# Output layer of the Hyena filter MLP: two row-tiled matmuls on a hidden state duplicated over both partition halves

A Trainium2 kernel in raw Bass, reviewed for correctness before it was run.

## The reference

~~~python
import math
import jax, jax.numpy as jnp
from jax import lax
import numpy as np
D_MODEL = 1024
BATCH = 1
SEQ = 1024
DEPTH = 1
DEC_BATCH = 1
DEC_SEQ = 256
PAST_LEN = 128
N_ATT_HEADS = 4
ATT_HEAD_DIM = 64
ATT_V_DIM = 2 * ATT_HEAD_DIM
ROT_DIM = ATT_HEAD_DIM // 4
ROPE_THETA = 500000.0
Q_BLOCK = 128
ATT_QK_W = N_ATT_HEADS * 2 * ATT_HEAD_DIM
ATT_V_W = N_ATT_HEADS * ATT_V_DIM
HY_WIDTH = 512
FILTER_EMB = 33
FILTER_HIDDEN = 64
DECAY_TARGET = 1e-2
FAST_DECAY_PCT = 0.3
SLOW_DECAY_PCT = 1.5
N_BRANCH = 2
IN_W = 2 * ATT_QK_W + ATT_V_W + 3 * HY_WIDTH + N_BRANCH * D_MODEL
N_MEM = 256
X_HEADS = 4
X_HEAD_DIM = D_MODEL // X_HEADS
N_EXPERTS = 16
EC_CAPACITY_FACTOR = 2
EXPERT_FF = 1024
EPS = 1e-6
kernel_name = "hybrid_diffattn_hyena_ec_encoder"
F32 = jnp.float32
def rmsnorm(x, g):
    xf = x.astype(F32)
    y = xf * lax.rsqrt(jnp.mean(xf * xf, axis=-1, keepdims=True) + EPS)
    return (y * g.astype(F32)).astype(x.dtype)
def rope_partial(t, pos):
    inv = ROPE_THETA ** (-jnp.arange(0, ROT_DIM, 2, dtype=F32) / ROT_DIM)
    ang = pos[:, None] * inv[None, :]
    cos = jnp.cos(ang)[:, None, None, :]
    sin = jnp.sin(ang)[:, None, None, :]
    tr = t[..., :ROT_DIM].astype(F32)
    t1, t2 = tr[..., :ROT_DIM // 2], tr[..., ROT_DIM // 2:]
    rot = jnp.concatenate([t1 * cos - t2 * sin, t1 * sin + t2 * cos], axis=-1)
    return jnp.concatenate([rot.astype(t.dtype), t[..., ROT_DIM:]], axis=-1)
def diff_attention(q, k, v, lam):
    B, L, H, _, dh = q.shape
    nb = L // Q_BLOCK
    qb = q.reshape(B, nb, Q_BLOCK, H, 2, dh).transpose(1, 0, 2, 3, 4, 5)
    scale = dh ** -0.5
    def block(qi):
        s = jnp.einsum('bqhcd,bkhcd->bhcqk', qi, k).astype(F32) * scale
        p = jax.nn.softmax(s, axis=-1)
        w = p[:, :, 0] - lam * p[:, :, 1]
        return jnp.einsum('bhqk,bkhe->bqhe', w.astype(v.dtype), v)
    o = lax.map(block, qb)
    return o.transpose(1, 0, 2, 3, 4).reshape(B, L, H, v.shape[-1])
def short_conv(u, w, b):
    up = jnp.pad(u, ((0, 0), (1, 1), (0, 0)))
    return up[:, :-2] * w[0] + up[:, 1:-1] * w[1] + up[:, 2:] * w[2] + b
def hyena_filter(L, w1, b1, w2, b2, w3, freq):
    t = jnp.linspace(0.0, 1.0, L, dtype=F32)[:, None]
    bands = (FILTER_EMB - 1) // 2
    wpos = 2.0 * math.pi * jnp.arange(L, dtype=F32)[:, None] / L
    f = jnp.linspace(1e-4, bands - 1, bands, dtype=F32)[None, :]
    z = jnp.concatenate([t, jnp.cos(f * wpos), -jnp.sin(f * wpos)], axis=-1)
    fr = freq.astype(F32)
    h = jnp.sin(fr * (z @ w1.astype(F32) + b1.astype(F32)))
    h = jnp.sin(fr * (h @ w2.astype(F32) + b2.astype(F32)))
    h = (h @ w3.astype(F32)).reshape(L, 2, HY_WIDTH)
    max_decay = math.log(DECAY_TARGET) / FAST_DECAY_PCT
    min_decay = math.log(DECAY_TARGET) / SLOW_DECAY_PCT
    deltas = jnp.abs(jnp.linspace(min_decay, max_decay, HY_WIDTH, dtype=F32))
    h = h * jnp.exp(-t[:, :, None] * deltas)
    kern = jnp.concatenate([h[:, 0], jnp.zeros((1, HY_WIDTH), F32), h[1:, 1][::-1]], axis=0)
    return kern / jnp.sum(jnp.abs(kern), axis=0, keepdims=True)
def long_conv(z, kern, bias):
    L = z.shape[1]
    zf32 = z.astype(F32)
    zf = jnp.fft.rfft(zf32, n=2 * L, axis=1)
    kf = jnp.fft.rfft(kern, n=2 * L, axis=0)
    y = jnp.fft.irfft(zf * kf[None], n=2 * L, axis=1)[:, :L]
    return (y + zf32 * bias.astype(F32)).astype(z.dtype)
def cross_attention(h, mem, wq, wkv, wo):
    B, L, _ = h.shape
    M = mem.shape[1]
    q = (h @ wq).reshape(B, L, X_HEADS, X_HEAD_DIM)
    kv = (mem @ wkv).reshape(B, M, 2, X_HEADS, X_HEAD_DIM)
    s = jnp.einsum('bqhd,bkhd->bhqk', q, kv[:, :, 0]).astype(F32) * (X_HEAD_DIM ** -0.5)
    p = jax.nn.softmax(s, axis=-1)
    o = jnp.einsum('bhqk,bkhd->bqhd', p.astype(h.dtype), kv[:, :, 1]).reshape(B, L, D_MODEL)
    return o @ wo
def expert_choice_ffn(h, w_router, w_gate, w_up, w_down):
    B, L, D = h.shape
    T = B * L
    xt = h.reshape(T, D)
    cap = EC_CAPACITY_FACTOR * T // N_EXPERTS
    aff = jax.nn.softmax((xt @ w_router).astype(F32), axis=-1)
    g, idx = lax.top_k(aff.T, cap)
    xe = xt[idx]
    he = jax.nn.silu(jnp.einsum('ecd,edf->ecf', xe, w_gate)) * jnp.einsum('ecd,edf->ecf', xe, w_up)
    ye = jnp.einsum('ecf,efd->ecd', he, w_down) * g[..., None].astype(h.dtype)
    y = jnp.zeros((T, D), h.dtype).at[idx.reshape(-1)].add(ye.reshape(-1, D))
    return y.reshape(B, L, D)
def encoder_layer(x, mem, P, l):
    B, L, _ = x.shape
    pos = jnp.arange(L, dtype=F32)
    u = rmsnorm(x, P['norm_mix'][l])
    proj = u @ P['w_in'][l]
    o1 = ATT_QK_W
    o2 = o1 + ATT_QK_W
    o3 = o2 + ATT_V_W
    o4 = o3 + 3 * HY_WIDTH
    q, k, v, hy, gates = jnp.split(proj, [o1, o2, o3, o4], axis=-1)
    q = rope_partial(q.reshape(B, L, N_ATT_HEADS, 2, ATT_HEAD_DIM), pos)
    k = rope_partial(k.reshape(B, L, N_ATT_HEADS, 2, ATT_HEAD_DIM), pos)
    v = v.reshape(B, L, N_ATT_HEADS, ATT_V_DIM)
    lam_init = 0.8 - 0.6 * math.exp(-0.3 * l)
    lam = (jnp.exp(jnp.sum(P['lambda_q1'][l].astype(F32) * P['lambda_k1'][l].astype(F32)))
           - jnp.exp(jnp.sum(P['lambda_q2'][l].astype(F32) * P['lambda_k2'][l].astype(F32)))
           + lam_init)
    a = diff_attention(q, k, v, lam)
    a = rmsnorm(a, P['subln'][l]) * (1.0 - lam_init)
    a = a.reshape(B, L, ATT_V_W) @ P['w_br_attn'][l]
    hy = short_conv(hy, P['hy_conv_w'][l], P['hy_conv_b'][l])
    x0, x1, hv = jnp.split(hy, 3, axis=-1)
    kern = hyena_filter(L, P['filt_w1'][l], P['filt_b1'][l], P['filt_w2'][l],
                        P['filt_b2'][l], P['filt_w3'][l], P['filt_freq'][l])
    hz = long_conv(hv * x1, kern, P['filt_bias'][l]) * x0
    hz = hz @ P['w_br_hyena'][l]
    g = jax.nn.sigmoid(gates.astype(F32)).astype(x.dtype).reshape(B, L, N_BRANCH, D_MODEL)
    x = x + (g[:, :, 0] * a + g[:, :, 1] * hz) @ P['w_out'][l]
    x = x + cross_attention(rmsnorm(x, P['norm_x'][l]), rmsnorm(mem, P['norm_mem'][l]),
                            P['w_xq'][l], P['w_xkv'][l], P['w_xo'][l])
    x = x + expert_choice_ffn(rmsnorm(x, P['norm_ffn'][l]), P['w_router'][l],
                              P['w_exp_gate'][l], P['w_exp_up'][l], P['w_exp_down'][l])
    return x
def run_trunk(x, mem, P, norm_final):
    for l in range(DEPTH):
        x = encoder_layer(x, mem, P, l)
    return rmsnorm(x, norm_final)
def setup_inputs(seed: int = 0) -> dict:
    key = jax.random.key(seed)
    ks = iter(jax.random.split(key, 40))
    def nrm(shape, scale):
        return jax.random.normal(next(ks), shape, F32) * scale
    def gain(shape):
        return 1.0 + nrm(shape, 0.02)
    Dl = DEPTH
    D = D_MODEL
    return {
        'x_prompt': nrm((BATCH, SEQ, D), 1.0),
        'x_sample': nrm((DEC_BATCH, DEC_SEQ, D), 1.0),
        'mem_prompt': nrm((BATCH, N_MEM, D), 1.0),
        'mem_sample': nrm((DEC_BATCH, N_MEM, D), 1.0),
        'norm_mix': gain((Dl, D)),
        'w_in': nrm((Dl, D, IN_W), D ** -0.5),
        'lambda_q1': nrm((Dl, ATT_HEAD_DIM), 0.1),
        'lambda_k1': nrm((Dl, ATT_HEAD_DIM), 0.1),
        'lambda_q2': nrm((Dl, ATT_HEAD_DIM), 0.1),
        'lambda_k2': nrm((Dl, ATT_HEAD_DIM), 0.1),
        'subln': gain((Dl, ATT_V_DIM)),
        'w_br_attn': nrm((Dl, ATT_V_W, D), ATT_V_W ** -0.5),
        'hy_conv_w': nrm((Dl, 3, 3 * HY_WIDTH), 3 ** -0.5),
        'hy_conv_b': nrm((Dl, 3 * HY_WIDTH), 0.02),
        'filt_w1': nrm((Dl, FILTER_EMB, FILTER_HIDDEN), FILTER_EMB ** -0.5),
        'filt_b1': nrm((Dl, FILTER_HIDDEN), 0.1),
        'filt_w2': nrm((Dl, FILTER_HIDDEN, FILTER_HIDDEN), FILTER_HIDDEN ** -0.5),
        'filt_b2': nrm((Dl, FILTER_HIDDEN), 0.1),
        'filt_w3': nrm((Dl, FILTER_HIDDEN, 2 * HY_WIDTH), FILTER_HIDDEN ** -0.5),
        'filt_freq': gain((Dl, FILTER_HIDDEN)),
        'filt_bias': nrm((Dl, HY_WIDTH), 1.0),
        'w_br_hyena': nrm((Dl, HY_WIDTH, D), HY_WIDTH ** -0.5),
        'w_out': nrm((Dl, D, D), D ** -0.5),
        'norm_x': gain((Dl, D)),
        'norm_mem': gain((Dl, D)),
        'w_xq': nrm((Dl, D, D), D ** -0.5),
        'w_xkv': nrm((Dl, D, 2 * D), D ** -0.5),
        'w_xo': nrm((Dl, D, D), D ** -0.5),
        'norm_ffn': gain((Dl, D)),
        'w_router': nrm((Dl, D, N_EXPERTS), D ** -0.5),
        'w_exp_gate': nrm((Dl, N_EXPERTS, D, EXPERT_FF), D ** -0.5),
        'w_exp_up': nrm((Dl, N_EXPERTS, D, EXPERT_FF), D ** -0.5),
        'w_exp_down': nrm((Dl, N_EXPERTS, EXPERT_FF, D), EXPERT_FF ** -0.5),
        'norm_final': gain((D,)),
    }
def reference(x_prompt, x_sample, mem_prompt, mem_sample, norm_mix, w_in, lambda_q1, lambda_k1,
              lambda_q2, lambda_k2, subln, w_br_attn, hy_conv_w, hy_conv_b, filt_w1, filt_b1,
              filt_w2, filt_b2, filt_w3, filt_freq, filt_bias, w_br_hyena, w_out, norm_x, norm_mem,
              w_xq, w_xkv, w_xo, norm_ffn, w_router, w_exp_gate, w_exp_up, w_exp_down, norm_final):
    P = dict(norm_mix=norm_mix, w_in=w_in, lambda_q1=lambda_q1, lambda_k1=lambda_k1,
             lambda_q2=lambda_q2, lambda_k2=lambda_k2, subln=subln, w_br_attn=w_br_attn,
             hy_conv_w=hy_conv_w, hy_conv_b=hy_conv_b, filt_w1=filt_w1, filt_b1=filt_b1,
             filt_w2=filt_w2, filt_b2=filt_b2, filt_w3=filt_w3, filt_freq=filt_freq,
             filt_bias=filt_bias, w_br_hyena=w_br_hyena, w_out=w_out, norm_x=norm_x,
             norm_mem=norm_mem, w_xq=w_xq, w_xkv=w_xkv, w_xo=w_xo, norm_ffn=norm_ffn,
             w_router=w_router, w_exp_gate=w_exp_gate, w_exp_up=w_exp_up, w_exp_down=w_exp_down)
    y_prompt = run_trunk(x_prompt, mem_prompt, P, norm_final)
    y_sample = run_trunk(x_sample, mem_sample, P, norm_final)
    return (y_prompt, y_sample)
_drawn_inputs = setup_inputs
def setup_inputs(seed=0):
    import zlib
    import numpy as np
    out = dict(_drawn_inputs(seed))
    spreads = {}
    factors = {'lambda_q1': 3.806,
     'lambda_k2': 8.0,
     'subln': 4.708,
     'hy_conv_b': 2.698,
     'filt_b1': 7.639,
     'filt_b2': 5.995,
     'filt_freq': 8.0,
     'norm_x': 8.0,
     'norm_mem': 8.0,
     'norm_ffn': 3.974,
     'norm_final': 2.837}
    for name, (base, spread) in spreads.items():
        noise = np.random.default_rng([zlib.crc32(name.encode()), seed]).standard_normal(out[name].shape)
        drawn = base * np.exp(spread * noise) if base else spread * noise
        out[name] = __import__('jax').numpy.asarray(drawn.astype(out[name].dtype))
    for name, factor in factors.items():
        out[name] = (out[name] * factor).astype(out[name].dtype)
    return out
~~~

## The kernel before

This version passed the check below.

Parts that the change does not touch are left out, as marked.

~~~python
from contextlib import ExitStack
import numpy as np
import concourse.bass as bass
from concourse import mybir
F32 = mybir.dt.float32
U32 = mybir.dt.uint32
BF16 = mybir.dt.bfloat16
ACT = mybir.ActivationFunctionType
ALU = mybir.AluOpType
AX = mybir.AxisListType
P = 128
D = 1024
KD = D // P
LP, LS = 1024, 256
T = LP + LS
NTP, NTS = LP // P, LS // P
NT = NTP + NTS
CHUNKS = [(0, 512), (512, 512), (1024, 256)]
HEADS, DH, DV = 4, 64, 128
ROT = DH // 4
HY = 512
HG = HY // P
EMB, FH = 33, 64
COL_K, COL_V, COL_HY = 512, 1024, 1536
COL_GA, COL_GB = 3072, 4096
NMEM = 256
XH, XD = 4, 256
NE, FF = 16, 1024
CP, CS = 2 * LP // NE, 2 * LS // NE
CE = CP + CS
EPS = 1e-6
LAM_INIT = 0.2
PI_LOW = 3.1415925
INV_2PI = float(np.float32(1 / (2 * np.pi)))
TWO_PI_A = 6.28125
TWO_PI_B = float(2 * np.pi - 6.28125)
ROUND = 12582912.0
V_MIX, V_X, V_MEM, V_FFN = 0, 8, 16, 24
V_CW, V_CB, V_FB, V_SUB, V_FREQ, V_B1, V_B2 = 32, 68, 80, 84, 85, 86, 87
NV = 88
def shape_tables():
# ... lines 42 to 47 left out
    lo, hi = np.log(1e-2) / 1.5, np.log(1e-2) / 0.3
    deltas = np.abs(np.linspace(lo, hi, HY).astype(f))
    for n in (LP, LS):
        t = np.linspace(0.0, 1.0, n).astype(f)
# ... lines 52 to 57 left out
    feat = np.ascontiguousarray(np.concatenate(feats).T)
    decay = np.ascontiguousarray(np.concatenate(decays).reshape(NT, P, HY).transpose(1, 0, 2))
    def angles(n, k, t, fn):
        return fn(np.pi * ((t[:, None] * (2 * k + 1)[None, :]) % (4 * n)) / (2 * n))
    def rows(m):
        kinds, n, w = m.shape
        return np.ascontiguousarray(m.reshape(kinds, n // P, P, w).transpose(2, 0, 1, 3).astype(f))
# ... lines 65 to 78 left out
    return {
        "feat": feat, "decay": decay,
        "fwd_e": rows(te), "fwd_o": rows(to), "fwd_s": rows(ts),
        "inv_e": rows(te.transpose(0, 2, 1)[back] / LP), "inv_o": rows(to.transpose(0, 2, 1) / LP),
        "inv_s": rows(ts.transpose(0, 2, 1)[back] / LS),
        "rope_cos": cos, "rope_sin": sin, "ident": np.eye(P, dtype=f), "reverse": np.eye(P, dtype=f)[::-1],
    }
# ... lines 86 to 101 left out
SEMS = """dve_step vec_zero vec_in vec_tr rev_in feat_in decay_in fwd_in inv_in
mlp_mm mlp_used arg_ready sin_ready h_mm h_dve tap_abs taps_sum sums_ready h_pool norm_mm invn_ready
dft_mm dft_act dft_dve dft_kept dft_pool x_in_0 x_in_1 x_in_2 x_in_3 x_in_4 norm_act xn_ready xn_tr ut_ready
hy_in_0 hy_in_1 hy_in_2 hy_mm raw_ready pad_zero  conv_done z_ready z_tr zt_ready
# ... lines 106 to 116 left out
def encoder_kernel(nc, a, out_p, out_s):
# ... lines 118 to 121 left out
    acc = nc.dram_tensor("residual_rows", [T, D], F32, kind="Internal").ap()
    hn = nc.dram_tensor("normed_rows", [T, D], F32, kind="Internal").ap()
    hn_quarters = hn.rearrange("t (j n) -> (t j) n", j=4)
    acc_quarters = acc.rearrange("t (j n) -> (t j) n", j=4)
    with ExitStack() as ctx:
        sem = {n: ctx.enter_context(nc.semaphore(n)) for n in SEMS}
        arena = ctx.enter_context(nc.sbuf_tensor("arena", [P, 204 * 256], F32))
        PS = ctx.enter_context(nc.psum_tensor("banks", [P, 8, 512], F32))
# ... lines 130 to 137 left out
        def small(name, shape, dt=F32):
            return ctx.enter_context(nc.sbuf_tensor(name, shape, dt))
# ... lines 140 to 154 left out
        UT = at(0, KD, T)
        XS = at(80, NT, D)
        XN = [at(194 + 4 * i, D) for i in range(2)]
        SQJ = at(202, D // 2).bitcast(BF16)
        FEAT, H1, ARG, RND, H2 = at(60, T), at(65, T), at(70, T), at(75, T), at(140, T)
        W3F, W1F, W2F, VROW = at(145, 2 * HY), at(149, P), at(149.5, P), at(150, P)
        SF, DF = at(80, NT, HY), at(100, NT, HY)
        DEC = at(120, NT, HY)
        TAP, HAB, HACC = at(188, 2, 2, HY), at(196, 2, HY), at(200, 2, HY)
        Z = at(40, HG, T)
        ZT = at(60, NT, HY)
        HYW = [at(154 + 4 * i, KD, P) for i in range(3)] + [at(120, KD, P), at(124, KD, P)]
        RAW, CX, CH = [at(166, LP + LS + 4), at(171.25, LP + LS + 4)], at(176.5, T), at(182, T)
        RAW0, CX0 = at(68, LP + LS + 4), at(73.25, T)
        FWE, FWO, FWDS = at(120, 4, 2, 256), at(128, 2, 4, 512), at(144, 4, P)
        HALF = at(146, 4, HY)
        KSP, KSS = at(154, 4, 4 * HY), at(80, 4, HY)
        FOLD = at(186, 2, 2, HY)
        AB, T0, T1 = at(194, 4, HY), [at(182, HY), at(92, HY)], at(202, HY)
        TE = [at(194, 2, HY)] * 4 + [at(178, 2, HY)] * 2 + [at(88, 2, HY)] * 4
        INVE, INVO, INVS = at(94, 4, 2, 256), at(102, 2, 4, 512), at(118, 4, P)
        V, AO, AT = at(80, NT, HY), at(60, NT, HY), at(120, HEADS, T)
        WV, COS, SIN = at(120, KD, HY), at(136, LP), at(140, LP)
        VD1, VD2, VD4, VD3 = at(194, 4, 256), at(198, 4, 256), at(184, 4, 256), WV[:, 0:4, 256:512]
        VROWS = [[at(60 + 8 * b + 2 * j, 4, P) for j in range(4)] for b in range(2)]
        VKEPT = [at(188 + j, 256) for j in range(3)]
        PP = [[at(120 + 8 * i + 4 * c, LP) for c in range(2)] for i in range(2)]
        WT = [at(144 + 4 * i, KD, P) for i in range(2)]
        WQK = [(at(kb, KD, P), at(kb + 4, KD, P)) for kb in (144, 160, 110, 160)]
        QKRAW, RT = [at(168, T), at(173, T)], at(178, T)
        QK = [[at(100 + 5 * i, T) for i in range(2)], [at(184 + 5 * i, T) for i in range(2)]]
        LAMV = at(152, 4, DH)
        SQ = at(182, DV)
        MT = at(60, KD, T)
        HT2 = T // 2
        GN = HT2 // 2
        UD1, UD2, UD4 = at(194, 4, HT2), at(110, 4, HT2), at(100, 4, HT2)
        UD3 = UT[:, 0:4, HT2:T]
        MGW = [(at(o, HG, P), at(o + 2, HG, P), at(o + 4, KD, P), at(o + 8, KD, P)) for o in (152, 170)]
        MGS = [(at(o + 12, 4, P), at(o + 14, 4, P), MGW[b][3][:, 0:4, :], at(o + 16, 4, P)) for b, o in enumerate((152, 170))]
        SG = [at(140, 2, T)] * (KD - 1) + [at(156, 2, T)]
        KEPT = [at(188 + 1.25 * i, GN) for i in range(3)]
        WO = [at(0, KD, 512), at(16, KD, 512)]
        WD1, WD2, WD4, WD3 = at(32, 4, 512), at(100, 4, 512), at(108, 4, 512), WO[1][:, 0:4, :]
        ROWS = [[at(176 + 6 * b + 2 * i, 4, P) for i in range(3)] for b in range(2)]
        WKEPT = [at(188 + 2 * i, 512) for i in range(3)]
        X = at(120, NT, D)
        MEMT, MS = at(40, KD, 2 * NMEM), at(160, 4, D)
        U2T = MT
        XKW = [at(kb, KD, P) for kb in (160, 56, 168, 172, 168, 172, 168, 172)]
        XQW = [(at(o, KD, P), at(o + 4, KD, P)) for o in (168, 182)]
        XQS = [(at(o, 4, P), at(o + 2, 4, P), XQW[b][1][:, 0:4, :], at(o2, 4, P)) for b, o, o2 in ((0, 176, 180), (1, 190, 114))]
        QD1, QD4 = at(194, 4, HT2), at(104, 4, HT2)
        QD2, QD3 = [at(kb, HT2) for kb in (160, 162.5, 165, 117.5)], U2T[:, 0:4, HT2:T]
        QKEPT = [at(56 + 1.25 * i, GN) for i in range(3)]
        QX, KX = at(0, KD, T), at(100, KD, 2 * NMEM)
        WXV, VM = [at(176, KD, 512), at(60, KD, 512)], at(160, 4, D)
        XP, PT = [at(176 + 4 * i, XH, NMEM) for i in range(2)], [at(184 + 4 * i, 2 * XH, P) for i in range(2)]
        OT = QX
        WXO = [at(76, KD, 512), at(40, KD, 512)]
        XD1, XD2, XD4, XD3 = at(60, 4, 512), at(68, 4, 512), at(92, 4, 512), [at(kb, 512) for kb in (58, 116, 118, 192)]
        XROWS = [[at(100 + 6 * b + 2 * i, 4, P) for i in range(3)] for b in range(2)]
        XKEPT = [at(kb, 512) for kb in (56, 112, 114)]
        HT = OT
        PARTS = at(191, 2 * P)
        LG, AFP, AFS = at(176, NT, NE), at(177, LP // 2)[0:2 * NE], at(179, LS)[0:NE]
        VALP, IDXP = at(180, CP)[0:2 * NE], at(180.5, CP)[0:2 * NE].bitcast(U32)
        VALS, IDXS = at(181, CS)[0:NE], at(181.25, CS)[0:NE].bitcast(U32)
        SLOT_P = at(182, CP)[0:2 * NE]
        SLOT_I, SLOT_V = at(184, CS + P)[0:NE], at(186, CS + P)[0:NE]
        RM = at(188, 2, 16)
        SORTED = at(189, 2, 2 * NE)
        FIRST = at(190, 3, NE)
        WG, WU = [at(120, KD, 512), at(0, KD, 512)], [at(136, KD, 512), at(16, KD, 512)]
        WD = [at(32, KD, 512), at(48, KD, 512)]
        XE, XEQ = at(100, D), at(104, 256)
        XET, HE = at(108, KD, CE), at(113, KD, CE)
        SL = at(152, 2, CE)
        YP, YS = at(156, D), at(160, 256)
        GROW = at(162, D)
        FIN_AT = [64, 72, 80, 88, 166]
        FIN = [at(FIN_AT[t // 2] + 4 * (t % 2), D) for t in range(NT)]
        LASTP, LASTQ, GQ, SAMEROW = at(174, D), at(178, 256), at(179, 256), at(180, P)
        LSUM = at(181, 8)
# ... lines 239 to 247 left out
        BESIDE = {(1, 0): [("layer", 0), ("layer", 1)], (1, 1): [("layer", 2)], (3, 0): [("turn", 0)],
# ... lines 249 to 255 left out
        DFT_KIND, DFT_INPUT = [0, 1, 0, 1, 2, 3, 4, 4, 2, 3], [0, 0, 1, 1, 0, 0, 0, 1, 1, 1]
        DFT_STEPS = [4, 8, 4, 40, 4, 8, 4, 20, 4, 40]
        DFT_READ = [4, 8, 4, 4, 4, 8, 4, 4, 4, 4]
        DFT_ALL = sum(DFT_STEPS)
        DFT_COPIED = [0, 2, 4, 6, 7, 8]
        def dft_read(q):
            return sum(DFT_STEPS[:q]) + DFT_READ[q]
        DFT_KEPT_READ = sum(DFT_STEPS[:3]) + 4 + 20
        def spectrum(tile, kind):
            return KSP[:, tile, kind * HY:(kind + 1) * HY] if tile < 4 else KSS[:, kind, :]
        N_MEM, N_FFN = NT + 4, 2 * NT + 4
        def n_x(t):
            return NT + t if t < 4 else NT + 4 + t
        tiles = [slice(t * P, (t + 1) * P) for t in range(NT)]
        def keys(i):
            return (0, LP) if i < NTP else (LP, LS)
        QUERY_TILES = list(range(NT))
        def query_tile(u):
            return QUERY_TILES[u % NT]
        W_HEAD = 2 * NTP + NTS
        UNITS = HEADS * NT
        XORDER = list(range(NTP, NT)) + list(range(NTP))
        XPAIRS = NTP // 2
# ... lines 279 to 297 left out
        QK_JOBS = [[(0, 0)], [(1, 0)], [(1, 1)], [(0, 1)], [(0, 2), (1, 2)]]
        SPAN = 2 * len(QK_JOBS)
# ... lines 300 to 304 left out
        GATES = 2 * KD
# ... lines 306 to 311 left out
        FIRST_DONE = {(0, G1): 1, (0, G2): 2, (0, G6): 3, (0, G5): 4, (0, G7): 5, (1, G1): 6, (1, G2): 7, (1, G6): 8, (1, G5): 9,
# ... lines 313 to 315 left out
        FIRST_SUMS = [(1, 3, 4), (2, 5, 6)]
# ... lines 317 to 320 left out
        PAIRS = NT // 2
# ... lines 322 to 326 left out
        VALUE_SUMS = 4 + 4 * PAIRS
        def gate_cols(n):
            return slice(GN * n, GN * (n + 1)), slice(HT2 + GN * n, HT2 + GN * (n + 1))
        QGROUPS = KD
        GATES_MM, GATES_EACH, LOADS_MERGE = 7 * GATES, 3 * GATES, 64 * (KD // 2)
# ... lines 332 to 336 left out
            return 2 * B + 2 if B < KD - 2 else GATES
        HALF_TURN = [(i + ROT // 2 if i < ROT // 2 else i - ROT // 2) if i < ROT else i for i in range(32)]
        block = ctx.enter_context(nc.Block())
        @block.sync
        def _(sp):
            sp.dma_start(ident[:, :], a["ident"]).then_inc(sem["vec_in"], 16)
            def x_load(i):
                x = a["x_prompt"] if 2 * i < NTP else a["x_sample"]
                r = 2 * i * P - (0 if 2 * i < NTP else LP)
                sp.dma_start(XS[:, 2 * i:2 * i + 2, :], x[0][r:r + 2 * P, :].rearrange("(t p) d -> p t d", p=P)
                             ).then_inc(sem[f"x_in_{i}"], 16)
            x_load(0)
            sp.wait_ge(sem["vec_zero"], 1)
            for row, v, r in ((V_MIX, a["norm_mix"], 8), (V_X, a["norm_x"], 8), (V_MEM, a["norm_mem"], 8),
                              (V_FFN, a["norm_ffn"], 8), (V_CB, a["hy_conv_b"], 12), (V_FB, a["filt_bias"], 4),
                              (V_SUB, a["subln"], 1)):
                sp.dma_start(VROW[row:row + r, :], v[0].rearrange("(r c) -> r c", c=P)).then_inc(sem["vec_in"], 16)
            sp.dma_start(VROW[V_CW:V_CW + 36, :], a["hy_conv_w"][0].rearrange("k (r c) -> (k r) c", c=P)).then_inc(sem["vec_in"], 16)
            for row, v in ((V_FREQ, a["filt_freq"]), (V_B1, a["filt_b1"]), (V_B2, a["filt_b2"])):
                sp.dma_start(VROW[row:row + 1, 0:FH], v).then_inc(sem["vec_in"], 16)
            x_load(1)
            def hyena_load(b):
                c0 = COL_HY + HY * (1 + b % 2) + P * (b // 2)
                sp.dma_start(HYW[b % 3], blocked(w_in, c0, P)).then_inc(sem[f"hy_in_{b % 3}"], 16)
            hyena_load(0)
            for i in range(2, NT // 2):
                x_load(i)
            sp.wait_ge(sem["pad_zero"], 1)
            sp.dma_start(FEAT[0:EMB, :], a["feat"]).then_inc(sem["feat_in"], 16)
            sp.dma_start(W1F[0:EMB, 0:FH], a["filt_w1"][0]).then_inc(sem["feat_in"], 16)
            sp.dma_start(W2F[0:FH, 0:FH], a["filt_w2"][0]).then_inc(sem["feat_in"], 16)
            sp.dma_start(W3F[0:FH, :], a["filt_w3"][0]).then_inc(sem["feat_in"], 16)
            hyena_load(1)
            hyena_load(2)
            sp.dma_start(DEC, a["decay"]).then_inc(sem["decay_in"], 16)
            sp.dma_start(mirror[:, :], a["reverse"]).then_inc(sem["rev_in"], 16)
            sp.dma_start(rw[:, :, 0:NE], blocked(a["w_router"][0], 0, NE)).then_inc(sem["rev_in"], 16)
            for b in range(3, 2 * HG):
                sp.wait_ge(sem["hy_mm"], 3 * (b - 2))
                hyena_load(b)
            sp.wait_ge(sem["h_mm"], NT)
            sp.wait_ge(sem["h_dve"], taps_at(NT - 1)[1])
            sp.dma_start(FWE, a["fwd_e"]).then_inc(sem["fwd_in"], 16)
            sp.dma_start(FWO, a["fwd_o"]).then_inc(sem["fwd_in"], 16)
            sp.dma_start(FWDS, a["fwd_s"].rearrange("p a b c -> p (a b) c")).then_inc(sem["fwd_in"], 16)
            def factor_load(g):
                if g >= 2:
                    sp.wait_ge(sem["hy_mm"], 3 * (2 * HG + g - 1))
                sp.dma_start(HYW[3 + g % 2], blocked(w_in, COL_HY + P * g, P)).then_inc(sem[f"hy_in_{g % 2}"], 16)
            sp.wait_ge(sem["dft_mm"], 28)
# ... lines 387 to 397 left out
            sp.wait_ge(sem["hy_mm"], 9 * HG)
            sp.dma_start(WV, blocked(w_in, COL_V, HY)).then_inc(sem["wv_in"], 16)
            sp.wait_ge(sem["dft_dve"], DFT_ALL)
            for h in range(HEADS):
# ... lines 402 to 437 left out
            def xq_load(i):
                for row in range(2):
                    sp.dma_start(XQW[i % 2][row], blocked(a["w_xq"][0], (2 * i + row) * P, P)).then_inc(sem[f"mg_in_{i % 2}"], 16)
            sp.wait_ge(sem["xn_ready"], N_MEM + 4)
            xk_load(0)
# ... lines 443 to 474 left out
            for t in range(NT):
# ... lines 476 to 480 left out
                if t == NTP - 1:
                    sp.wait_ge(sem["acc_out"], 16 * NTP)
                    expert_halves(0, True, (0, 1))
            sp.wait_ge(sem["acc_out_s"], 16 * NTS)
            sp.wait_ge(sem["xo2_mm"], 7 * XPAIRS + 4)
            sp.wait_ge(sem["rt_mm"], 3 * (XPAIRS + 1))
            sp.wait_ge(sem["gather_p"], 16)
            sp.wait_ge(sem["gather_s"], 16)
            expert_halves(0, True, (2, 3, 4, 5))
            sp.dma_start(GROW, a["norm_final"].unsqueeze(0).to_broadcast([P, D])).then_inc(sem["gain_in"], 16)
            with sp.Fori(1, NE) as e:
# ... lines 492 to 507 left out
        def _(pool):
# ... lines 509 to 635 left out
            pool.wait_ge(sem["acc_out_s"], 16 * NTS)
            gather(0, True)
            gather(1, False)
            scatter(0, True)
            with pool.Fori(1, NE - 1) as e:
                gather(e + 1, False)
# ... lines 642 to 647 left out
            pool.wait_ge(sem["scol_ready"], last * 2 + 2)
            pool.tensor_tensor(turn[:, :], ones[:, 0:1], ones[:, 0:1], ALU.mult)
            pool.indirect_dma_start(LASTP, None, acc, bass.IndirectOffsetOnAxis(ap=out_p_idx[:, 0:1], axis=0)).then_inc(sem["gather_p"], 16)
            pool.indirect_dma_start(LASTQ, None, acc_quarters, bass.IndirectOffsetOnAxis(ap=out_q_idx[:, 0:1], axis=0)).then_inc(sem["gather_s"], 16)
            pool.wait_ge(sem["fin_out"], 16 * NT)
            pool.wait_ge(sem["y_out"], last * 3 + 1)
            pool.indirect_dma_start(out_s[0].rearrange("t (j n) -> (t j) n", j=4), bass.IndirectOffsetOnAxis(ap=last_q[:, 0:1], axis=0),
                                    YS, None).then_inc(sem["scatter_s"], 16)
            pool.wait_ge(sem["y_out"], last * 3 + 3)
            pool.indirect_dma_start(out_p[0], bass.IndirectOffsetOnAxis(ap=out_p_idx[:, 0:1], axis=0), YP, None).then_inc(sem["scatter_p"], 16)
        @block.tensor
        def _(pe):
            def product(out, pairs):
                for n, (l, r) in enumerate(pairs):
                    last = pe.matmul(out, l, r, start=(n == 0), stop=(n == len(pairs) - 1))
                return last
            def wait(name, v):
                pe.wait_ge(sem[name], v)
            wait("vec_in", 16 * 12)
            pe.transpose(PS[:, 0, 0:NV], VROW[0:NV, :], ident[0:NV, 0:NV]).then_inc(sem["vec_tr"], 1)
            def turn_rows(q):
                wait("xn_ready", q + 1)
                for half in range(2):
                    if q >= 1:
                        wait("ut_ready", 2 * (q - 1) + half + 1)
                    for k in range(4):
                        last = pe.transpose(PS[:, 6 + half, k * P:(k + 1) * P], XN[q % 2][:, tiles[4 * half + k]], ident[:, :])
                    last.then_inc(sem["xn_tr"], 1)
            for t in range(4):
                turn_rows(t)
            wait("hy_in_0", 16)
            wait("ut_ready", 8)
            for m in range(4):
                for k in (2 * m, 2 * m + 1):
                    last = pe.matmul(PS[:, 0, :], HYW[0][:, k, :], UT[:, k, 0:512], start=(k == 0), stop=(k == KD - 1))
                turn_rows(4 + m)
            last.then_inc(sem["hy_mm"], 1)
            for t in range(NTP, NT):
                turn_rows(t)
            def filter_layer(layer, n):
                c0, cn = CHUNKS[n]
                w, h = ((W1F, FEAT), (W2F, H1))[layer]
                if n == 2:
                    wait("mlp_used", 3 * layer + 1)
                product(PS[:, 6 + n % 2, 0:cn], [(w, h[:, c0:c0 + cn])]).then_inc(sem["mlp_mm"], 1)
            def filter_taps(r):
                if r == 0:
                    wait("sin_ready", 2)
                if r in (0, 7):
                    wait("zt_ready", 3 if r == 0 else 6)
                else:
                    wait("h_dve", taps_at(r - 1)[0])
                product(PS[:, 6, :], [(H2[:, tiles[r]], W3F[:, 0:HY])])
                product(PS[:, 7, :], [(H2[:, tiles[r]], W3F[:, HY:2 * HY])]).then_inc(sem["h_mm"], 1)
            def filter_norms():
                wait("sums_ready", 1)
                for s in range(2):
                    for g in range(HG):
                        last = product(PS[:, 6, 4 * s + g:4 * s + g + 1], [(HACC[:, s, tiles[g]], ones[:, 0:1])])
                last.then_inc(sem["norm_mm"], 1)
            def dft(q, c, s):
                b, kind_of_step = 4 * (q % 2), DFT_KIND[q]
                if q >= 2:
                    wait("dft_dve", dft_read(q - 2))
                if q == 5:
                    wait("dft_kept", 2)
                if kind_of_step == 4:
                    for kind in (0, 2, 1, 3):
                        product(PS[:, b + kind, :], [(FWDS[:, kind, :], (c, s)[kind // 2][:, NTP + kind % 2, :])]
                                ).then_inc(sem["dft_mm"], 1)
                elif kind_of_step % 2 == 0:
                    j = kind_of_step // 2
                    for kind in (0, 2, 1, 3):
                        product(PS[:, b + kind, :], [(FWE[:, kind, m, tiles[j]], (c, s)[kind // 2][:, 2 * (kind % 2) + m, :])
                                                     for m in range(2)]).then_inc(sem["dft_mm"], 1)
                else:
                    for n, j in enumerate((kind_of_step // 2, kind_of_step // 2 + 2)):
                        for kind in range(2):
                            product(PS[:, b + 2 * n + kind, :], [(FWO[:, kind, m, tiles[j]], (c, s)[kind][:, 4 + m, :])
                                                                 for m in range(4)]).then_inc(sem["dft_mm"], 1)
            def hyena_chunk(b, n, slot, first_bank):
                c0, cn = CHUNKS[n]
                product(PS[:, first_bank + n, 0:cn], [(HYW[slot][:, k, :], UT[:, k, c0:c0 + cn]) for k in range(KD)]
                        ).then_inc(sem["hy_mm"], 1)
            def turn_z(g):
                wait("z_ready", g + 1)
                for part, (n0, n1) in enumerate(((0, 4), (4, 8), (8, 10))):
                    if part == 2:
                        wait("zt_ready", 3 * g + 1)
                    for r in range(n0, n1):
                        if r < 4:
                            first, end, by = 512 * (r % 2) + 2 * (r // 2), 512 * (r % 2 + 1), 4
                        elif r < NTP:
                            first, end, by = 256 * (r % 4) + 1, 256 * (r % 4 + 1), 2
                        else:
                            first, end, by = LP + r - NTP, T, 2
                        last = pe.transpose(PS[:, 6 + part % 2, (r - n0) * P:(r - n0 + 1) * P],
                                            Z[:, g, first:end:by], ident[:, :])
                    last.then_inc(sem["z_tr"], 1)
            wait("feat_in", 64)
            wait("ut_ready", 2 * NT)
            for n in range(3):
                filter_layer(0, n)
            for b in range(2 * HG):
                wait(f"hy_in_{b % 3}", 16 * (b // 3 + 1))
                if b >= 2:
                    wait("raw_ready", b - 1)
                for n in range(3):
                    if b or n:
                        hyena_chunk(b, n, b % 3, 3 * (b % 2))
                    for kind, r in BESIDE.get((b, n), []):
                        if kind == "layer":
                            wait("sin_ready", 1)
                            filter_layer(1, r)
                        elif kind == "taps":
                            filter_taps(r)
                        elif kind == "norms":
                            filter_norms()
# ... lines 766 to 793 left out
            for g in range(HG):
# ... lines 795 to 799 left out
                else:
                    wait("inv_used", g)
                product(PS[:, 4, :], [(spectrum(j, 2 + k)[:, tiles[g]], INVO[:, k, j, :]) for k in range(2) for j in range(4)]
                        ).then_inc(sem["inv_mm"], 1)
                if g == 0:
                    wait("dft_pool", 8)
                product(PS[:, 3, 0:256], [(FOLD[:, j, k, tiles[g]], INVE[:, k, j, :]) for k in range(2) for j in range(2)])
                product(PS[:, 3, 256:512], [(spectrum(2 + j, k)[:, tiles[g]], INVE[:, 2 + k, j, :])
                                            for k in range(2) for j in range(2)]).then_inc(sem["inv_mm"], 1)
                for odd in range(2):
                    last = product(PS[:, 5, odd * P:(odd + 1) * P],
                                   [(KSS[:, 2 * odd + s, tiles[g]], INVS[:, 2 * odd + s, :]) for s in range(2)])
                last.then_inc(sem["inv_mm"], 1)
            def project_job(h, j, halves):
                for half in halves:
# ... lines 815 to 824 left out
                    for part, chunk, ks in pieces:
                        c0, cn = CHUNKS[chunk]
                        n = part if chunk == 2 else 0
                        for k in ks:
                            last = pe.matmul(PS[:, job_bank(h, j), n * cn:(n + 1) * cn], WQK[h][part][:, k, :], UT[:, k, c0:c0 + cn],
                                             start=(k == 0), stop=(k == KD - 1))
                    if half == 1:
                        last.then_inc(sem["qk_mm"], 1)
            def scores(u):
# ... lines 834 to 842 left out
                for n in range(0, kn, 512):
                    m = min(512, kn - n)
                    for c in range(2):
                        half = slice(c * DH, (c + 1) * DH)
                        last = pe.matmul(PS[:, 2 * c + n // 512, 0:m], q[half, tiles[i]], k[half, k0 + n:k0 + n + m],
                                         start=True, stop=True, tile_position=(c * DH, 0))
                        if n + m == kn:
                            last.then_inc(sem["s_mm"], 1)
            def turn_map(u):
                before, groups = turned(u)
                wait("w_ready", u + 1)
                for g in range(groups):
                    if u >= 1:
                        wait("wt_ready", turned(u - 1)[0] + min(g + 1, turned(u - 1)[1]))
                    for m in range(4 * g, min(4 * g + 4, keys(query_tile(u))[1] // P)):
                        last = pe.transpose(PS[:, 4 + g, (m % 4) * P:(m % 4 + 1) * P], PP[u % 2][0][:, tiles[m]], ident[:, :])
                    last.then_inc(sem["w_tr"], 1)
            def values(u):
# ... lines 861 to 865 left out
                wait("wt_ready", before + groups)
                product(PS[:, 6, (u % 4) * P:(u % 4 + 1) * P],
                        [(WT[u % 2][:, m, :], V[:, k0 // P + m, tiles[h]]) for m in range(kn // P)]).then_inc(sem["pv_mm"], 1)
            for j in range(5):
                project_job(0, j, (0, 1))
            wait("wv_in", 16)
            def value_product(i, which):
# ... lines 873 to 892 left out
                for k in range(4):
                    last = pe.matmul(PS[:, bank, 0:256], l[:, k, :], r[:, k, :], start=(k == 0 and which in (G1, G2, G5)),
                                     stop=(k == 3), skip_group_check=which in (G3, G4, G6, G7))
                last.then_inc(sem["v_mm"], 1)
# ... lines 897 to 919 left out
            def gate_product(g, which):
# ... lines 921 to 923 left out
                t1, t2 = gate_cols(n)
                half = slice(GN * n, GN * (n + 1))
                first, second = slice(0, 4), slice(4, KD)
                l, r, bank = {G1: (ga[:, first, :], UT[:, first, t1], 0), G2: (ga[:, second, :], UT[:, second, t1], 1),
                              G3: (s4, UT[:, second, t2], 2), G4: (gb[:, second, :], UD4[:, :, half], 0),
# ... lines 929 to 953 left out
                for k in range(4):
                    last = pe.matmul(PS[:, 3 * (g % 2) + bank, 0:GN], l[:, k, :], r[:, k, :],
                                     start=(k == 0 and which in (G1, G2, G5)), stop=(k == 3), skip_group_check=which in (G3, G4, G6, G7))
                last.then_inc(sem["gate_mm"], 1)
            def branch(B):
                wa, wh = MGW[B % 2][0:2]
                for r in range(5):
                    cols = slice(256 * r, 256 * (r + 1))
                    if 5 * B + r >= 2:
                        wait("m_ready", 5 * B + r - 1)
                    product(PS[:, 6 + (5 * B + r) % 2, 0:256], [(wa[:, k, :], AT[:, k, cols]) for k in range(HG)])
                    product(PS[:, 6 + (5 * B + r) % 2, 256:512], [(wh[:, k, :], Z[:, k, cols]) for k in range(HG)]).then_inc(sem["branch_mm"], 1)
            def sub_turn(q0):
                for q in range(q0, q0 + 3):
                    h, n = q // 3, q % 3
                    wait("at_ready", q - 1) if q >= 2 else wait("sub_ready", HEADS)
                    for t in range(4 * n, min(4 * n + 4, NT)):
                        last = pe.transpose(PS[:, 6 + q % 2, (t % 4) * P:(t % 4 + 1) * P], AO[:, t, tiles[h]], ident[:, :])
                    last.then_inc(sem["sub_tr"], 1)
            wait("exp_ready", 2 * UNITS)
# ... lines 974 to 1009 left out
            def row_product(i, which):
# ... lines 1011 to 1035 left out
                for k in range(4):
                    last = pe.matmul(PS[:, bank, :], l[:, k, :], r[:, k, :], start=(k == 0 and which in (G1, G2, G5)),
                                     stop=(k == 3), skip_group_check=which in (G3, G4, G6, G7))
                last.then_inc(sem["wo_mm"], 1)
# ... lines 1040 to 1064 left out
            QUERY_SUMS = VALUE_SUMS + 4 * KD + 4 + 4 * PAIRS
            def keys_product(B):
# ... lines 1067 to 1069 left out
                if B >= 4:
                    wait("xk_ready", B - 1)
                product(PS[:, key_bank(B), :], [(XKW[B][:, k, :], MEMT[:, k, :]) for k in range(KD)]).then_inc(sem["xb_mm"], 1)
            def query_product(g, which):
                i, n = g // 2, g % 2
                ga, gb = XQW[i % 2]
                s1, s2, s3, s4 = XQS[i % 2]
                t1, t2 = gate_cols(n)
                half = slice(GN * n, GN * (n + 1))
                l, bank = {G1: (ga[:, 0:4, :], 0), G2: (ga[:, 4:KD, :], 1), G3: (s4, 2), G4: (gb[:, 4:KD, :], 0),
                           G5: (s1, 2), G6: (s2, 0), G7: (s3, 0)}[which]
# ... lines 1081 to 1112 left out
                for k in range(4):
                    last = pe.matmul(PS[:, 3 * (g % 2) + bank, 0:GN], l[:, k, :], r(k), start=(k == 0 and which in (G1, G2, G5)),
                                     stop=(k == 3), skip_group_check=which in (G3, G4, G6, G7))
                last.then_inc(sem["gate_mm"], 1)
# ... lines 1117 to 1135 left out
            for q in range(8):
                m, n = q % 4, q // 4
                wait(f"wxv_in_{n}", 16)
                if q >= 4:
                    wait("vm_ready", q - 3)
                product(PS[:, q % 4, :], [(MEMT[:, k, tiles[m]], WXV[n][:, k, :]) for k in range(KD)]).then_inc(sem["vm_mm"], 1)
            def cross_scores(i):
                t = XORDER[i]
# ... lines 1144 to 1146 left out
                for hx in range(XH):
                    last = product(PS[:, 2 * (i % 2) + hx // 2, (hx % 2) * NMEM:(hx % 2 + 1) * NMEM],
                                   [(QX[:, 2 * hx + j, tiles[t]], KX[:, 2 * hx + j, m0:m0 + NMEM]) for j in range(2)])
                last.then_inc(sem["xs_mm"], 1)
# ... lines 1151 to 1170 left out
            XO_SUMS = QUERY_SUMS + 4 * (KD // 2)
# ... lines 1172 to 1237 left out
            def logits(pair):
                wait("rt_parts", pair + 1)
                for n, t in enumerate((2 * pair, 2 * pair + 1)):
                    s = logit_slot(t)
                    product(PS[:, 4, s * NE:(s + 1) * NE], [(PARTS[:, tiles[n]], fold[:, :])]).then_inc(sem["rt_mm"], 1)
            wait("rev_in", 32)
            wait("pad_zero", 8)
# ... lines 1245 to 1286 left out
            pe.transpose(PS[:, 3, 0:2 * NE], SLOT_P, ident[0:2 * NE, 0:2 * NE])
            pe.transpose(PS[:, 3, 2 * NE:4 * NE], VALP, ident[0:2 * NE, 0:2 * NE]).then_inc(sem["slots_tr"], 1)
            wait("aff_ready", 2)
            for m in range(NTS):
# ... lines 1291 to 1293 left out
            wait("sorted_ready", 1)
            product(PS[:, 2, 0:4 * NE], [(mirror[:, :], SORTED.rearrange("p k h -> p (k h)"))]).then_inc(sem["reversed"], 1)
            wait("slots_ready", 2)
            pe.transpose(PS[:, 4, NE:2 * NE], SLOT_I[:, CS:CS + P], ident[0:NE, 0:NE])
            pe.transpose(PS[:, 4, 2 * NE:3 * NE], SLOT_V[:, CS:CS + P], ident[0:NE, 0:NE]).then_inc(sem["idx_tr"], 1)
            def turn_slots(e, first):
                if first:
# ... lines 1301 to 1324 left out
            def down_prompt(e, first):
# ... lines 1326 to 1328 left out
                for n in range(2):
                    wait(f"ed{n}", e * 16 + 16)
                    product(PS[:, 6 + n, :], [(HE[:, f, 0:CP], WD[n][:, f, :]) for f in range(FF // P)]).then_inc(sem["dn_mm"], 1)
            def down_sample():
                for f in range(FF // P):
# ... lines 1334 to 1358 left out
            wait("fin_act", NT + 2)
            product(PS[:, 0, 0:1], [(SAMEROW, LSUM[:, 0:1])]).then_inc(sem["norm_mm"], 1)
        @block.scalar
        def _(act):
# ... lines 1363 to 1375 left out
            def sines(layer):
                act.wait_ge(sem["arg_ready"], layer + 1)
                act.activation((H1, H2)[layer], ARG, ACT.Sin).then_inc(sem["sin_ready"], 1)
            def magnitudes(r):
                act.wait_ge(sem["h_dve"], taps_at(r)[1])
# ... lines 1381 to 1659 left out
        def _(dve):
# ... lines 1661 to 1718 left out
            def decayed(r):
                if r == 0:
                    dve.wait_ge(sem["decay_in"], 16)
                else:
                    taps.wait()
                dve.wait_ge(sem["h_mm"], r + 1)
                if r >= 2:
                    dve.wait_ge(sem["h_pool"], 2 * (r - 1))
# ... lines 1727 to 1896 left out
            def maxima(u):
                kn = keys(query_tile(u))[1]
                for c in range(2):
                    dve.wait_ge(sem["s_mm"], 2 * u + c + 1)
                    s = PS[:, 2 * c:2 * c + 2, :].rearrange("p b n -> p (b n)")[:, 0:kn]
                    dve.tensor_reduce(att[:, u % 2, 0, c:c + 1], s, AX.X, ALU.max, negate=True).then_inc(sem["smax_ready"], 1)
            def output(u):
                h, i = u // NT, query_tile(u)
# ... lines 1905 to 2303 left out
            def fin_scaled(t):
                dve.scalar_tensor_tensor(FIN[t], FIN[t], stat[:, 2, t:t + 1], GROW, ALU.mult, ALU.mult).then_inc(sem["fin_ready"], 1)
            def last_added(dst, bank, gate, row):
                dve.scalar_tensor_tensor(dst, bank, gate, row, ALU.mult, ALU.add).then_inc(sem["fin_rec"], 1)
            last = NE - 1
            dve.wait_ge(sem["gain_in"], 80)
# ... lines 2310 to 2339 left out
_INS = ["x_prompt", "x_sample", "mem_prompt", "mem_sample", "norm_mix", "w_in", "lambda_q1", "lambda_k1",
# ... lines 2341 to 2343 left out
_OUTS = [(1, LP, D), (1, LS, D)]
def build(nc, arrays):
    a = {n: nc.dram_tensor(f"in_{n}", v.shape, F32, kind="ExternalInput").ap() for n, v in arrays.items()}
    outs = [nc.dram_tensor(f"out_{i}", s, F32, kind="ExternalOutput").ap() for i, s in enumerate(_OUTS)]
# ... lines 2348 to 2357 left out
~~~

## The change

The last filter layer contracts over only 64 hidden units but ran as two matmuls padded to 128 rows. The change duplicates the second hidden layer on partitions 64 to 127 by loading `filt_w2`, `filt_freq` and `filt_b2` twice. It places the second half of `filt_w3` on those upper partitions. The two output products then run as 64-row tiles at positions (0, 0) and (64, 0), into banks 6 and 7, so they can overlap in the PE array.

~~~diff
--- before.py
+++ after.py
@@ -351,10 +351,11 @@
                               (V_FFN, a["norm_ffn"], 8), (V_CB, a["hy_conv_b"], 12), (V_FB, a["filt_bias"], 4),
                               (V_SUB, a["subln"], 1)):
                 sp.dma_start(VROW[row:row + r, :], v[0].rearrange("(r c) -> r c", c=P)).then_inc(sem["vec_in"], 16)
             sp.dma_start(VROW[V_CW:V_CW + 36, :], a["hy_conv_w"][0].rearrange("k (r c) -> (k r) c", c=P)).then_inc(sem["vec_in"], 16)
-            for row, v in ((V_FREQ, a["filt_freq"]), (V_B1, a["filt_b1"]), (V_B2, a["filt_b2"])):
-                sp.dma_start(VROW[row:row + 1, 0:FH], v).then_inc(sem["vec_in"], 16)
+            for row, v, half in ((V_FREQ, a["filt_freq"], 0), (V_B1, a["filt_b1"], 0), (V_B2, a["filt_b2"], 0),
+                                 (V_FREQ, a["filt_freq"], 1), (V_B2, a["filt_b2"], 1)):
+                sp.dma_start(VROW[row:row + 1, half * FH:(half + 1) * FH], v).then_inc(sem["vec_in"], 16)
             x_load(1)
             def hyena_load(b):
                 c0 = COL_HY + HY * (1 + b % 2) + P * (b // 2)
                 sp.dma_start(HYW[b % 3], blocked(w_in, c0, P)).then_inc(sem[f"hy_in_{b % 3}"], 16)
@@ -363,10 +364,13 @@
                 x_load(i)
             sp.wait_ge(sem["pad_zero"], 1)
             sp.dma_start(FEAT[0:EMB, :], a["feat"]).then_inc(sem["feat_in"], 16)
             sp.dma_start(W1F[0:EMB, 0:FH], a["filt_w1"][0]).then_inc(sem["feat_in"], 16)
-            sp.dma_start(W2F[0:FH, 0:FH], a["filt_w2"][0]).then_inc(sem["feat_in"], 16)
-            sp.dma_start(W3F[0:FH, :], a["filt_w3"][0]).then_inc(sem["feat_in"], 16)
+            for half in range(2):
+                sp.dma_start(W2F[0:FH, half * FH:(half + 1) * FH], a["filt_w2"][0]).then_inc(sem["feat_in"], 16)
+            for side in range(2):
+                sp.dma_start(W3F[side * FH:(side + 1) * FH, side * HY:(side + 1) * HY],
+                             a["filt_w3"][0][:, side * HY:(side + 1) * HY]).then_inc(sem["feat_in"], 16)
             hyena_load(1)
             hyena_load(2)
             sp.dma_start(DEC, a["decay"]).then_inc(sem["decay_in"], 16)
             sp.dma_start(mirror[:, :], a["reverse"]).then_inc(sem["rev_in"], 16)
@@ -662,9 +666,9 @@
                     last = pe.matmul(out, l, r, start=(n == 0), stop=(n == len(pairs) - 1))
                 return last
             def wait(name, v):
                 pe.wait_ge(sem[name], v)
-            wait("vec_in", 16 * 12)
+            wait("vec_in", 16 * 14)
             pe.transpose(PS[:, 0, 0:NV], VROW[0:NV, :], ident[0:NV, 0:NV]).then_inc(sem["vec_tr"], 1)
             def turn_rows(q):
                 wait("xn_ready", q + 1)
                 for half in range(2):
@@ -696,10 +700,13 @@
                 if r in (0, 7):
                     wait("zt_ready", 3 if r == 0 else 6)
                 else:
                     wait("h_dve", taps_at(r - 1)[0])
-                product(PS[:, 6, :], [(H2[:, tiles[r]], W3F[:, 0:HY])])
-                product(PS[:, 7, :], [(H2[:, tiles[r]], W3F[:, HY:2 * HY])]).then_inc(sem["h_mm"], 1)
+                for side in range(2):
+                    rows = slice(side * FH, (side + 1) * FH)
+                    last = pe.matmul(PS[:, 6 + side, :], H2[rows, tiles[r]], W3F[rows, side * HY:(side + 1) * HY],
+                                     start=True, stop=True, tile_position=(side * FH, 0))
+                last.then_inc(sem["h_mm"], 1)
             def filter_norms():
                 wait("sums_ready", 1)
                 for s in range(2):
                     for g in range(HG):
@@ -743,9 +750,9 @@
                             first, end, by = LP + r - NTP, T, 2
                         last = pe.transpose(PS[:, 6 + part % 2, (r - n0) * P:(r - n0 + 1) * P],
                                             Z[:, g, first:end:by], ident[:, :])
                     last.then_inc(sem["z_tr"], 1)
-            wait("feat_in", 64)
+            wait("feat_in", 96)
             wait("ut_ready", 2 * NT)
             for n in range(3):
                 filter_layer(0, n)
             for b in range(2 * HG):
~~~

## The check

The check is the build for the chip, then a run in the instruction-level simulator with its race detector on. The run must end, and the outputs must be finite and agree with the reference within bounds. The ways it can end:

A. it passes
B. a data race: two accesses to the same memory (SBUF, PSUM or DRAM) that nothing orders, a PSUM bank conflict among them
C. a semaphore race: a wait that different increments can meet, or an increment or clear that is not ordered with a wait and can change what the wait sees
D. deadlock or hang: instructions wait on each other for ever, whether the build finds the cycle, the simulator stops, or the run times out
E. NaN or inf turns up in an output or on the way
F. wrong values: finite, but they differ from the reference by more than the check allows
G. a read of memory that was never written or still holds another tile's data, or an access out of bounds
H. the build refuses the kernel: no space, an operand or instruction that the hardware rules do not allow, or a check of the builder such as low-precision accumulation
I. the chip stops the program with an error

## The review, before the run

**Semaphore counts.**
- `vec_in`: `ident` gives 1, the gain loop 7, `V_CW` 1 and the new loop 5. That is 14, and the wait is `16 * 14`.
- `feat_in`: `FEAT`, `W1F`, two `W2F` and two `W3F` loads make 6. The wait is 96.
- Both PE waits ask for the full total, so no partial count can satisfy them.
- `h_mm` still rises once per `filter_taps(r)`, so `dve.wait_ge(sem["h_mm"], r + 1)` and `sp.wait_ge(sem["h_mm"], NT)` keep their meaning.
- No other wait on `vec_in` or `feat_in` is visible. One in an omitted line would be a risk.

**Layer 1, upper half.** `W1F` is loaded only in columns 0:64 and `V_B1` only in half 0, so with zero padding the upper sums and biases are 0. `V_FREQ` is now non-zero there, but frequency times 0 is 0, so `H1` rows 64 to 127 stay 0. `W2F` rows 64 to 127 are never loaded and stay zero, so layer 2 ignores those rows anyway.

**Layer 2, upper half.** `W2F[0:FH, 64:128]` holds the same `w2`, and `V_FREQ` and `V_B2` have the same values in columns 64:128 of `VROW`. After the transpose these are partitions 64 to 127 of the vector table. `H2[64+i]` therefore equals `H2[i]`, provided the omitted argument code covers all 128 partitions. It must: `act.activation((H1, H2)[layer], ARG, ACT.Sin)` takes the whole tile. The old full-height tap product read all of `H2`, so unwritten rows would have been a read of memory that was never written.

**Tap products.** Side 0 uses `H2[0:64]` with `W3F[0:64, 0:512]`. Side 1 uses `H2[64:128]` with `W3F[64:128, 512:1024]`. Both sub-blocks are exactly what the DMAs write. The other two quadrants of `W3F` are no longer read. The old sum had 64 zero terms, so the values should not move.

**Tile legality.** Operands are [64, 128] and [64, 512] with a [128, 512] output. The passing `scores` code uses the same form with `tile_position=(c * DH, 0)`, fp32 and 512 columns. Row positions 0 and 64 match the operands' start partitions.

**PSUM.** The two row tiles write banks 6 and 7, never one bank together. Each output is one 2 KiB bank with its own `start=True, stop=True`. The waits before them (`zt_ready`, `h_dve`) are unchanged.

**One increment for two row tiles.** The increment sits on side 1 only. The Trainium skill's page "TensorE: Matmul & The Clock Gate" states that matmuls in different row groups still finish in program order, so one increment on the last is sound. This also covers the later reuse of `W3F` and `H2` space by `FWDS` at 144 KiB, which waits for `h_mm`.

**Memory.** `W3F` spans 145 to 149, `W1F` 149 to 149.5, `W2F` 149.5 to 150 and `VROW` 150 to 150.5 KiB. `DEC` ends at 140 and `H2` at 145. The new writes stay inside these tiles.

**Least trusted place.** Zeroing against the new DMAs. `W2F[0:64, 64:128]`, `W3F[64:128, 512:1024]` and `VROW[row, 64:128]` were pads filled only by a memset; now a DMA also writes them.
- `VROW` follows `sp.wait_ge(sem["vec_zero"], 1)`.
- The filter weights follow that wait and `sp.wait_ge(sem["pad_zero"], 1)`.
- The memsets are in omitted lines. If one pad's memset signalled a later `pad_zero` value and reached PE by another path, the DMA would race with it.
- That is unlikely, because the visible wait stands ahead of all these loads and the old PE read of the pads needed the memset to be complete.

**Python scope.** `half`, `side`, `rows` and `last` are assigned before use.

A 0.87, B 0.05, C 0.01, D 0.01, E 0.01, F 0.02, G 0.01, H 0.02, I 0.00

Forecast: A

## The result

The version passed the check. It also gave the right result on a Trainium2 chip.

## Which parts matter

Each of these was run through the same check:

- the change without its part at lines 355 to 356 (from `for row, v in ((V_FREQ, a["filt_freq"]), (V_B1, a["filt_b1"]), (V_B2, `) of the kernel before: deadlocked ("DeadlockException: Deadlock detected! / simulate(): machine quiescent with 48 timeline(s) still parked — deadlock: /   core 0 I-332: parked on SemWait { wait: SyncWait { sync_type: semaphore, id: 114, ant_name: Some("h_dve"), wait_mode: sem_ge_imm, wait_value: Some(3), wait_reg: None }, receive_overhead_ns: 35 }")
- the change without its part at lines 367 to 368 (from `sp.dma_start(W2F[0:FH, 0:FH], a["filt_w2"][0]).then_inc(sem["feat_in"]`) of the kernel before: deadlocked ("DeadlockException: Deadlock detected! / simulate(): machine quiescent with 30 timeline(s) still parked — deadlock: /   core 0 I-332: parked on SemWait { wait: SyncWait { sync_type: semaphore, id: 114, ant_name: Some("h_dve"), wait_mode: sem_ge_imm, wait_value: Some(3), wait_reg: None }, receive_overhead_ns: 35 }")
- the change without its part at lines 700 to 701 (from `product(PS[:, 6, :], [(H2[:, tiles[r]], W3F[:, 0:HY])])`) of the kernel before: passed the check

## Why

**Counts.** Order in code: SP raises `vec_in` by 16 for `ident`, for each of seven loads in the first loop, for the `V_CW` load and for each of five filter rows. That is 14 loads, or 224. The first PE instruction is `wait("vec_in", 16 * 14)`.

With the old three-row loop put back, 12 loads give 192. PE never leaves its first wait, and that run deadlocked with 48 timelines parked.

In the same way SP raises `feat_in` six times (`FEAT`, `W1F`, two `W2F`, two `W3F`), or 96. PE waits at `wait("feat_in", 96)`, after the row transposes and before `filter_layer(0, n)`. With the old pair of loads put back the total is 64, and that run deadlocked with 30 timelines parked.

Both messages name a wait on `h_dve` for 3, which fits a downstream victim. The visible `dve.wait_ge(sem["h_mm"], r + 1)` needs the tap products, and these come after both PE waits. Which engine holds I-332 is not shown.

These two runs settle the counts only. They stop before any value depends on the duplicated rows.

**Upper half of H2.** `W2F[0:FH, half * FH:(half + 1) * FH]` puts the same `filt_w2` in both column halves. `V_FREQ` and `V_B2` are loaded in both halves of `VROW`, and the transpose carries columns 64 to 127 to partitions 64 to 127. So row 64+i of `H2` repeats row i.

The third run tests this. The old `product(PS[:, 7, :], [(H2[:, tiles[r]], W3F[:, HY:2 * HY])])` read all 128 rows while the new loads had `filt_w3`'s second half only on rows 64 to 127. It passed, so the upper rows of `H2` hold the right values within the check's bounds.

That run also read the blocks of `W3F` that no DMA writes, rows 64 to 127 of the first half and rows 0 to 63 of the second. They must be zero: a read of never-written memory would have ended the run, and other values there would have added wrong terms to the sums.

It follows that the tiled matmuls are not needed for correctness. They drop the zero terms.

**Layer 1 upper half.** `V_B1` is loaded once and `W1F` only in columns 0:64. With zero pads the upper rows of `H1` are therefore zero. `W2F` rows 64 to 127 get no load and must have been written, because layer 2 multiplies the full height. The fill is in omitted lines; as long as it is finite, zero `H1` rows add nothing to `H2`.

**Row tiles.** `PS[:, 6 + side, :]` gives each tile its own bank, and `tile_position=(side * FH, 0)` matches the operands' start partition. The Trainium skill's "PSUM — Partial Sum Buffer" says that two row tiles of one tiling mode writing one bank and quadrant at the same time collide, so sharing a bank would have been the slip (not run).

The single `last.then_inc(sem["h_mm"], 1)` covers both products, because matmuls finish in program order ("TensorE: Matmul & The Clock Gate").

**Pads and DMAs.** `sp.wait_ge(sem["vec_zero"], 1)` and `sp.wait_ge(sem["pad_zero"], 1)` stand ahead of the new loads. The memsets are in omitted lines; the race detector raised nothing.

**Other slips, not run.** Leaving out `(V_B2, a["filt_b2"], 1)` while lowering the wait to 13 loads would leave the upper bias at the pad's zero. The second filter side would then be finite and wrong.

**Not settled.** No run shows whether the two tiles overlap or save time. No run isolates the `tile_position` argument or the `V_FREQ` and `V_B2` copies.

## On a chip

A simulator pass alone leaves open how concurrent row tiles and the single increment behave on silicon. Here the version also gave the right result on a Trainium2 chip. How often it was run and whether it became faster is not shown.

## The review in hindsight

The forecast was right. Two steps decided it. The first was the count of both semaphores: "That is 14, and the wait is `16 * 14`" and "make 6. The wait is 96". The two runs that put back fewer loads under the new waits deadlocked, as those counts imply.

The second was the argument that "`H2[64+i]` therefore equals `H2[i]`", with the remark that the old full-height product already read all of `H2`. The run with the old product on the new data passed, which confirms both the duplicate and the zero blocks of `W3F`.

The place named as least trusted, the pad memsets against the new DMAs, was not a fault. The review said that the deciding lines were omitted and argued from the visible waits, which was as far as the text allowed. It carried the largest single share of the non-pass weight, B at 0.05 of 0.13, which was proportionate. No real flaw shows.

## What to carry to other kernels

When a change adds loads on a counted semaphore, recount every increment against every wait. Two loads fewer than the wait counts on deadlocked here, and the reported wait was on another semaphore. When data is duplicated on spare partitions, follow every per-partition operand, weights, scale and bias alike, into the new half, and check that blocks no load writes are zeroed if a full-height product still reads them. Give concurrent row tiles separate PSUM banks, and where one increment stands for several matmuls, check that it sits on the last of them in program order.
